# A change to a kernel

A Trainium2 kernel in Tile. Each change is traced through the code before it is run; then its result is given, and at the end why.

## The inputs

From the reference program:

~~~python
D_MODEL = 1024
BATCH = 1
SEQ = 256
DEPTH = 2
CHUNK = 64
MEM_LEN = 256
Q_BLOCK = 128
N_MIXERS = 2
DA_HEADS = 6
DA_HEAD_DIM = 64
DA_WIDTH = DA_HEADS * 2 * DA_HEAD_DIM
HG_HEADS = 6
HG_KEY_DIM = 128
HG_VAL_DIM = 128
HG_KEY_WIDTH = HG_HEADS * HG_KEY_DIM
HG_VAL_WIDTH = HG_HEADS * HG_VAL_DIM
MEM_HEADS = 4
MEM_HEAD_DIM = 64
MEM_WIDTH = MEM_HEADS * MEM_HEAD_DIM
MIX_WIDTH = DA_WIDTH + MEM_WIDTH
D_FF_DENSE = 2816
N_EXPERTS = 8
TOP_K = 2
D_FF_EXPERT = 3584
EPS = 1e-6
MASK_VALUE = -1e30
N_A = (DEPTH + 1) // 2
N_B = DEPTH // 2
F32 = jnp.float32
RET_HEADS = 4
RET_DK = 256
RET_DV = 512
RET_CHUNK = 128
MLA_HEADS = 8
MLA_NOPE = 128
MLA_ROPE = 64
MLA_V = 128
MLA_Q_RANK = 256
MLA_KV_RANK = 256
ATTN_Q_BLOCK = 128
MOBA_HEADS = 16
MOBA_DH = D_MODEL // MOBA_HEADS
MOBA_BLOCK = 256
MOBA_TOPK = 3
MOBA_Q_CHUNK = 32
ROPE_THETA = 10000.0
LN_EPS = 1e-5
RMS_EPS = 1e-6
NEG = -1e30
DN_ALPHA = (2.0 * DEPTH) ** 0.25
DN_BETA = (8.0 * DEPTH) ** -0.25
N_ODD = DEPTH // 2
def setup_inputs(seed=0):
    out = dict(first_inputs(seed))
    for name, value in second_inputs(seed + 1).items():
        if name != "x":
            out[name + "_2"] = value
    for name, value in third_inputs(seed + 2).items():
        if name != "x":
            out[name + "_3"] = value
    return out
def setup_inputs(seed=0):
    import zlib
    import numpy as np
    out = dict(_drawn_inputs(seed))
    spreads = {}
    factors = {'a_mem_norm': 8.0,
     'b_out_norm': 3.324,
     'b_mem_norm': 8.0,
     'q_norm_even_2': 8.0,
     'kv_norm_even_2': 8.0,
     'norm_post_3': 2.958,
     'mlstm_conv_b_3': 2.692}
    for name, (base, spread) in spreads.items():
        noise = np.random.default_rng([zlib.crc32(name.encode()), seed]).standard_normal(out[name].shape)
        drawn = base * np.exp(spread * noise) if base else spread * noise
        out[name] = __import__('jax').numpy.asarray(drawn.astype(out[name].dtype))
    for name, factor in factors.items():
        out[name] = (out[name] * factor).astype(out[name].dtype)
    return out
~~~

## The kernel

This version passes the check below. Parts that the changes do not touch are left out, as marked.

~~~python
import math
from contextlib import ExitStack
import numpy as np
import concourse.bass as bass
import concourse.tile as tile
from concourse import mybir
from concourse._compat import with_exitstack
F32 = mybir.dt.float32
FR = mybir.dt.float32r
BF = mybir.dt.bfloat16
I32 = mybir.dt.int32
U32 = mybir.dt.uint32
U8 = mybir.dt.uint8
AF = mybir.ActivationFunctionType
ALU = mybir.AluOpType
AX = mybir.AxisListType
MUL, ADD, SUB, MAX, MIN = ALU.mult, ALU.add, ALU.subtract, ALU.max, ALU.min
P = 128
S = 256
D = 1024
NEG = -1e30
def f32(a):
    return np.ascontiguousarray(a, dtype=np.float32)
def constants():
# ... lines 25 to 33 left out
    for h in (64, 32, 16, 8, 4, 2, 1):
# ... lines 35 to 37 left out
        second = (i % (2 * h)) >= h
        lo = np.where(second, ref, i)[None, :]
        hi = np.where(second, i, ref)[None, :]
        lev.append((s_ > lo) & (s_ <= hi))
        sel.append(((seg[:, None] == seg[None, :]) & ~second[:, None])[:, second])
    sel.append(np.eye(P) > 0)
    suffix = i[:, None] > i[None, :]
    prefix = i[:, None] <= i[None, :]
# ... lines 46 to 64 left out
class Kern:
    def __init__(self, ctx, tc, ins, cst, out):
        self.ctx, self.tc, self.nc = ctx, tc, tc.nc
        self.i, self.c, self.out = ins, cst, out
        nc = self.nc
        self.V, self.A, self.G, self.T = nc.vector, nc.scalar, nc.gpsimd, nc.tensor
        self.n = 0
        mk = lambda name, bufs, **k: ctx.enter_context(tc.tile_pool(name=name, bufs=bufs, **k))
        self.cp = mk("cp", 1)
        self.xp = mk("xp", 1)
        self.wp = mk("wp", 1)
        self.kp = mk("kp", 1)
        self.sm = mk("sm", 4)
        self.tp = mk("tp", 1)
        self.ps = mk("ps", 1, space=bass.MemoryType.PSUM)
        self.NRAW, self.NHI, self.NLO, self.NK, self.NW = 3, 3, 3, 4, 5
        self.XM = 1
        self.x = self.xp.tile([P, 2, D], F32, name="x")
        self.added, self.turn = (None, 0), 0
        self.later, self.pace, self.spreading = [], 0, False
        self.setup()
    def spread(self, n):
        if not self.spreading:
            self.spreading = True
            for _ in range(min(n, len(self.later))):
                self.later.pop(0)()
            self.spreading = False
    def nm(self, s="t"):
        self.n += 1
        return f"{s}{self.n}"
    def small(self, n, dtype=F32, tag=None):
        return self.sm.tile([P, n], dtype, name=self.nm("s"), tag=tag or f"s{n}", bufs=6)
    def w2(self, shape=(P, 512), dtype=F32, tag="w2", bufs=None):
        return self.tp.tile(list(shape), dtype, name=self.nm("w"), tag=tag, bufs=bufs or self.NW)
    def bank(self, tag, shape=(P, 512), dtype=F32):
        return self.ps.tile(list(shape), dtype, name=self.nm("p"), tag="mm" if tag == "mm" else "q", bufs=4)
    def load(self, dst, src, eng=None):
        (eng or self.nc.sync).dma_start(dst, src)
    def const(self, name, pool=None, shape=None, dtype=F32):
        t = (pool or self.cp).tile(list(shape or self.c[name].shape), dtype, name=self.nm("c"))
        self.load(t, self.c[name])
        return t
    def bcast(self, src, n, pool, eng=None):
        t = pool.tile([P, n], F32, name=self.nm("b"))
        self.load(t, bass.AP(tensor=src.tensor, offset=src.offset, ap=[[0, P], [1, n]]), eng)
        return t
    def setup(self):
        self.ident = self.const("ident")
        self.gains = {}
        self.mem = self.load_mem()
    def load_mem(self):
        mem = self.big("kl", (P, 2, D))
        for m in range(2):
            self.load(mem[:, m], self.i["mem"][0, m * P:(m + 1) * P, :])
        return mem
    def columns(self, specs, pool=None):
        pool = pool or self.cp
        rows = 0
        groups, cur = [], []
        for key, ap, n in specs:
            if rows + n > P:
                groups.append(cur)
                cur, rows = [], 0
            cur.append((key, ap, n, rows))
            rows += n
        groups.append(cur)
        for g in groups:
            tot = g[-1][3] + g[-1][2]
# ... lines 133 to 137 left out
            t = pool.tile([P, tot], F32, name=self.nm("g"))
# ... lines 139 to 141 left out
    def rsq(self, v, scale=1.0, eps=0.0, mk=None):
        V = self.V
        n = v.shape[1]
        h, y, t = (mk() if mk else self.small(n, tag=f"r{n}") for _ in range(3))
        V.tensor_scalar(y, v, float(scale), float(eps), op0=MUL, op1=ADD)
        V.tensor_scalar(h, y, -0.5, None, op0=MUL)
        V.tensor_scalar(y.bitcast(I32), y.bitcast(I32), 1, None, op0=ALU.arith_shift_right)
        V.tensor_scalar(y.bitcast(I32), y.bitcast(I32), -1.0, float(0x5F3759DF), op0=MUL, op1=ADD)
        for _ in range(3):
            if n == 1:
                V.scalar_tensor_tensor(t, y, y, h, op0=MUL, op1=MUL)
            else:
                V.tensor_tensor(t, y, y, MUL)
                V.tensor_tensor(t, t, h, MUL)
            V.scalar_tensor_tensor(y, t, 1.5, y, op0=ADD, op1=MUL)
        return y
    def sumsq(self, x, w):
        ss = self.small(2)
        for m in range(2):
            junk = self.w2((P, w), BF)
            self.A.activation(junk, x[:, m, :w], AF.Square, accum_out=ss[:, m:m + 1])
        return ss
    def ktile(self):
        a = self.kp.tile([P, 8, S], FR, name=self.nm("kh"), tag="kh", bufs=self.NK)
        b = self.kp.tile([P, 8, S], FR, name=self.nm("kl"), tag="kl", bufs=self.NK)
        return a, b
    def big(self, which, shape, dtype=F32):
        return self.kp.tile(list(shape), dtype, name=self.nm("big"), tag=which, bufs=self.NK)
    def to_k(self, src, nk, kt, k0=0, gain=None, bias=None, scale=1.0):
        hi, lo = kt
        step = 1 if gain is not None else 2
        for k in range(0, nk, step):
            kk = min(step, nk - k)
            pt = self.bank("tp")
            pv = pt.rearrange("p (k t) -> p k t", t=S)
            for j in range(kk):
                for m in range(2):
                    self.T.transpose(pv[:, j, m * P:(m + 1) * P], src[:, m, (k + j) * P:(k + j + 1) * P], self.ident)
            h, l = hi[:, k0 + k:k0 + k + kk], lo[:, k0 + k:k0 + k + kk]
            if bias is not None:
                f = self.w2((P, S), tag="w1", bufs=2)
                if k % 2:
                    self.A.activation(f, pv[:, 0], AF.Identity, scale=gain[:, k:k + 1], bias=bias[:, k:k + 1])
                else:
                    self.V.tensor_scalar(f, pv[:, 0], gain[:, k:k + 1], bias[:, k:k + 1], op0=MUL, op1=ADD)
                self.A.activation(h[:, 0], f, AF.Copy)
                self.V.tensor_tensor(l[:, 0], f, h[:, 0].bitcast(F32), SUB)
            elif gain is not None:
                g = gain[:, k:k + 1]
                self.A.activation(h[:, 0], pv[:, 0], AF.Copy, scale=g)
                self.V.scalar_tensor_tensor(l[:, 0], pv[:, 0], g, h[:, 0].bitcast(F32), op0=MUL, op1=SUB)
            elif scale != 1.0:
                self.A.activation(h, pv[:, :kk], AF.Copy, scale=scale)
                self.V.scalar_tensor_tensor(l, pv[:, :kk], scale, h.bitcast(F32), op0=MUL, op1=SUB)
            else:
                self.A.activation(h, pv[:, :kk], AF.Copy)
                self.V.tensor_tensor(l, pv[:, :kk], h.bitcast(F32), SUB)
    def slot(self):
        pool, n = self.added
        self.turn = (self.turn + 1) % (self.NRAW + n)
        if self.turn < n:
            return pool.tile([P, 2048], F32, name=self.nm("raw"), tag="raw", bufs=n)
        return self.wp.tile([P, 2048], F32, name=self.nm("raw"), tag="raw", bufs=self.NRAW)
    def plain(self, parts, nk, w):
        raw = self.slot()
        rv = raw[:, :nk * w].rearrange("p (k c) -> p k c", k=nk)
        at = 0
        for ap in parts:
            wi = ap.shape[1]
            self.load(rv[:, :, at:at + wi], ap.rearrange("(k p) c -> p k c", p=P))
            at += wi
        return raw
    def weights(self, parts, nk, w):
        n = nk * w
        raw = self.plain(parts, nk, w)[:, :n]
        hi = self.wp.tile([P, 2048], FR, name=self.nm("whi"), tag="whi", bufs=self.NHI)[:, :n]
        lo = self.wp.tile([P, 2048], FR, name=self.nm("wlo"), tag="wlo", bufs=self.NLO)[:, :n]
        self.A.activation(hi, raw, AF.Copy)
        self.V.tensor_tensor(lo, raw, hi.bitcast(F32), SUB)
        self.spread(self.pace)
        return hi.rearrange("p (k c) -> p k c", k=nk), lo.rearrange("p (k c) -> p k c", k=nk)
    def linear(self, kts, nkt, parts, w, ms=((0, P), (P, P)), bias=None, k_first=0):
        out = [self.bank("mm") for _ in ms]
        step = max(1, min(nkt, 2048 // w))
        if bias is not None:
            for o, (a, n) in zip(out, ms):
                self.T.matmul(o[:n, :w], self.ones2[:, :n], bias, start=True, stop=False)
        for k0 in range(0, nkt, step):
            nk = min(step, nkt - k0)
            wh, wl = self.weights([ap[k0 * P:(k0 + nk) * P, :] for ap in parts], nk, w)
            for o, (a, n) in zip(out, ms):
                for k in range(nk):
                    kh, kl = kts[(k0 + k) // 8]
                    kk = (k0 + k) % 8
                    first, last = k0 + k == 0 and bias is None, k0 + k == nkt - 1
                    self.T.matmul(o[:n, :w], kh[:, kk, a:a + n], wh[:, k], start=first, stop=False)
                    self.T.matmul(o[:n, :w], kh[:, kk, a:a + n], wl[:, k], start=False, stop=False)
                    self.T.matmul(o[:n, :w], kl[:, kk, a:a + n], wh[:, k], start=False, stop=last)
        return out
    def linear_fm(self, kt, ap):
        wh, wl = self.weights([ap], 8, S)
        o = self.bank("mm", (P, 2, S))
        for b in range(2):
            sl = slice(b * P, (b + 1) * P)
            for k in range(8):
                self.T.matmul(o[:, b], wh[:, k, sl], kt[0][:, k], start=(k == 0), stop=False)
                self.T.matmul(o[:, b], wh[:, k, sl], kt[1][:, k], start=False, stop=False)
                self.T.matmul(o[:, b], wl[:, k, sl], kt[0][:, k], start=False, stop=(k == 7))
        return o
    def split_bias(self):
        b = self.w2((120, 124))
        hi = self.w2((120, 124), FR, tag="w1", bufs=2)
        self.load(b, self.i["b_in_3"][0].rearrange("(r c) -> r c", r=120))
        self.V.tensor_copy(hi, b)
        self.V.tensor_tensor(b, b, hi.bitcast(F32), SUB)
        dp = self.ctx.enter_context(self.tc.tile_pool(name="dp", bufs=1, space=bass.MemoryType.DRAM))
        self.brow = dp.tile([2, 14880], F32, name="brow")
        self.load(self.brow[0].rearrange("(r c) -> r c", r=120), hi.bitcast(F32))
        self.load(self.brow[1].rearrange("(r c) -> r c", r=120), b)
    def bias_rows(self, cols):
        r = self.p3.tile([2, 512], FR, name=self.nm("br"), tag="br", bufs=2)
        at = 0
        for c, w in cols:
            self.load(r[:, at:at + w].bitcast(F32), self.brow[:, c:c + w])
            at += w
        return r[:, :at]
    def residual(self, kts, nkt, W):
        for n in range(2):
            o = self.linear(kts, nkt, [W[:, n * 512:(n + 1) * 512]], 512)
            for m in range(2):
                xs = self.x[:, m, n * 512:(n + 1) * 512]
                self.V.tensor_tensor(xs, xs, o[m], ADD)
    def softmax_rows(self, s, G, p, sums):
        nb = self.small(G)
        self.V.tensor_reduce(nb, s, AX.X, MAX, negate=True)
        for g in range(G):
            self.A.activation(p[:, g], s[:, g], AF.Exp, bias=nb[:, g:g + 1], accum_out=sums[:, g:g + 1])
    def causal(self, m, heads, po, dv, sums):
        nk = P * (m + 1)
        G = 512 // nk
        T = self.T
        for h0 in range(0, len(heads), G):
            hs = heads[h0:h0 + G]
            n = len(hs)
            s = self.bank("at", (P, G, nk))
            for j, (qk, _) in enumerate(hs):
                for i, (q, k) in enumerate(qk):
                    T.matmul(s[:, j], q[:, m * P:(m + 1) * P], k[:, :nk], start=(i == 0), stop=False)
                T.matmul(s[:, j, m * P:], self.identb, self.causal_b, start=False, stop=True)
            p = self.w2((P, G, nk))
            self.softmax_rows(s[:, :n], n, p, sums[:, h0:h0 + n])
            pT = self.transposed([p[:, j, k * P:(k + 1) * P] for j in range(n) for k in range(m + 1)])
# ... lines 294 to 318 left out
    def transposed(self, blocks, eng=None, bufs=None, tag="w2"):
        pt = self.bank("tp", (P, 4, P))
        for j, b in enumerate(blocks):
            self.T.transpose(pt[:, j], b, self.ident)
        t = self.w2((P, 4, P), tag=tag, bufs=bufs)
        n = len(blocks)
        if eng == "A":
            self.A.activation(t[:, :n], pt[:, :n], AF.Copy)
        else:
            self.V.tensor_copy(t[:, :n], pt[:, :n])
        return t
    def mem_side(self, pool, gain, W):
        mem = self.mem or self.load_mem()
        self.mem = None
        r = self.rsq(self.sumsq(mem, D), 1.0 / D, 1e-6)
# ... lines 334 to 337 left out
        v = pool.tile([P, 2, S], F32, name=self.nm("mv"))
# ... lines 339 to 341 left out
        kT = pool.tile([P, 2, S], F32, name=self.nm("mkT"))
        self.fm(kk, 2, kT)
        return kT, v
    def fm(self, src, nb, dst, scale=None, offs=None):
        offs = offs or [b * P for b in range(nb)]
        for b0 in range(0, nb, 2):
            n = min(2, nb - b0)
            pt = self.bank("tp")
            pv = pt.rearrange("p (k t) -> p k t", t=S)
            for b in range(n):
                for m in range(2):
                    self.T.transpose(pv[:, b, m * P:(m + 1) * P], src[:, m, offs[b0 + b]:offs[b0 + b] + P], self.ident)
            if scale is None:
                self.V.tensor_copy(dst[:, b0:b0 + n], pv[:, :n])
            else:
                self.A.activation(dst[:, b0:b0 + n], pv[:, :n], AF.Copy, scale=scale)
    def block1_mix_a(self):
        I, V, A, T, tc = self.i, self.V, self.A, self.T, self.tc
        with tc.tile_pool(name=self.nm("pa"), bufs=1) as pool:
            W = I["a_w_in"][0]
            self.added = (pool, 1)
            kT_m, v_m = self.mem_side(pool, "a_mem_norm", I["a_w_mem_kv"][0])
            for m in range(2):
                self.load(self.x[:, m], I["x"][0, m * P:(m + 1) * P, :])
            dist = self.const("dist", pool)
            lv = pool.tile([P, 4, 64], F32, name="lamv")
# ... lines 368 to 375 left out
            neglam = pool.tile([P, 1], F32, name="neglam")
            V.tensor_tensor(neglam, le[:, 1:2], le[:, 0:1], SUB)
            V.tensor_scalar(neglam, neglam, -0.2, None, op0=ADD)
            sub = self.bcast(I["a_subln"], 128, pool)
# ... lines 380 to 387 left out
            qm = pool.tile([P, 2, S], F32, name=self.nm("qm"))
            for m in range(2):
                A.activation(qm[:, m], o[m][:, :S], AF.Copy, scale=rq[:, m:m + 1])
            qmT = pool.tile([P, 2, S], F32, name=self.nm("qmT"))
            self.fm(qm, 2, qmT)
            om = pool.tile([P, 2, S], F32, name=self.nm("om"))
            self.mem_attention(kT_m, v_m, qmT, om, 0)
            self.to_k(om, 2, ck, 6)
            for g in range(3):
                cat = pool.tile([P, 2, S], F32, name=self.nm("cat"), tag="cat", bufs=1)
                qk = [pool.tile([P, 2, S], F32, name=self.nm("qk"), tag=f"qk{j}", bufs=1) for j in range(2)]
                qkT = [pool.tile([P, 2, S], F32, name=self.nm("qkT"), tag=f"qkT{j}", bufs=2) for j in range(2)]
                v = pool.tile([P, 2, S], F32, name=self.nm("v"), tag="v", bufs=2)
                for j in range(3):
                    c0 = 768 * j + S * g
                    o = self.linear([xk], 8, [W[:, c0:c0 + S]], S)
                    t = v if j == 2 else qk[j]
                    for m in range(2):
                        A.activation(t[:, m], o[m][:, :S], AF.Copy, scale=(rq if j == 0 else rstd)[:, m:m + 1])
                    if j < 2:
                        self.fm(qk[j], 2, qkT[j])
                qT, kT = qkT
                for m in range(2):
                    nk = P * (m + 1)
                    sb = self.big("kh" if m == 0 else "kl", (P, 2, 2, S))
                    for j in range(2):
                        s = self.bank("at", (P, 2, S))
                        sl = slice(64 * j, 64 * j + 64)
                        for h in range(2):
                            T.matmul(s[:, h, :nk], qT[sl, h, m * P:(m + 1) * P], kT[sl, h, :nk], start=True, stop=True)
                        for h in range(2):
                            slope = 2.0 ** (-8.0 * (2 * g + h + 1) / 6)
                            V.scalar_tensor_tensor(sb[:, h, j, :nk], dist[:, m, :nk], -slope, s[:, h, :nk],
                                                   op0=MUL, op1=ADD)
                    po = self.bank("at")
                    r0 = self.small(2, tag="r0")
                    nb, sums = self.small(4), self.small(4)
                    for h in range(2):
                        V.tensor_reduce(nb[:, 2 * h:2 * h + 2], sb[:, h, :, :nk], AX.X, MAX, negate=True)
                        for j in range(2):
                            A.activation(sb[:, h, j, :nk], sb[:, h, j, :nk], AF.Exp, bias=nb[:, 2 * h + j:2 * h + j + 1],
                                         accum_out=sums[:, 2 * h + j:2 * h + j + 1])
                    r = self.small(4)
# ... lines 431 to 433 left out
                    for h in range(2):
                        cf = self.small(1)
                        V.scalar_tensor_tensor(cf, sums[:, 2 * h:2 * h + 1], neglam, r[:, 2 * h + 1:2 * h + 2],
                                               op0=MUL, op1=MUL)
                        V.scalar_tensor_tensor(aa[:, h, :nk], sb[:, h, 1, :nk], cf, sb[:, h, 0, :nk], op0=MUL, op1=ADD)
                    aT = self.transposed([aa[:, h, k * P:(k + 1) * P] for h in range(2) for k in range(m + 1)])
                    for h in range(2):
# ... lines 441 to 445 left out
            self.residual([ck], 8, I["a_w_out"][0])
            self.added = (None, 0)
    def head_rms(self, po, H, r0, gain, dst, gate=None):
        V, A = self.V, self.A
        ss = self.small(H)
        for h in range(H):
            junk = self.w2((P, P), BF, tag="w1", bufs=2)
            A.activation(junk, po[:, h * P:(h + 1) * P], AF.Square, accum_out=ss[:, h:h + 1])
        if r0 is not None:
            V.tensor_tensor(ss, ss, r0, MUL)
            V.tensor_tensor(ss, ss, r0, MUL)
        f = self.rsq(ss, 1.0 / P, 1e-6)
        if r0 is not None:
            V.tensor_tensor(f, f, r0, MUL)
        for h in range(H):
            V.scalar_tensor_tensor(dst[:, h * P:(h + 1) * P], po[:, h * P:(h + 1) * P], f[:, h:h + 1],
                                   gain if gate is None else gate[:, h * P:(h + 1) * P], op0=MUL, op1=MUL)
    def block1_dense(self):
        I, V, A = self.i, self.V, self.A
        W, Wd = I["dense_w_gate_up"][0], I["dense_w_down"][0]
        F = 2816
        xk = self.ktile()
        self.to_k(self.x, 8, xk, gain=self.gains["dense_norm"])
        rstd = self.rsq(self.sumsq(self.x, D), 1.0 / D, 1e-6)
        hk = [self.ktile() for _ in range(3)]
        with self.tc.tile_pool(name=self.nm("pd"), bufs=1) as pool:
            self.later, self.pace = self.adaptive(pool), 1
            self.swiglu([xk], W, F, rstd, hk, ((0, P), (P, P)))
            self.residual(hk, F // P, Wd)
            self.spread(len(self.later))
            self.pace = 0
    def swiglu(self, kts, W, F, rstd, hk, ms):
        V, A, T = self.V, self.A, self.T
        f = 0
        while f < F:
            w = min(512, F - f)
            nb = w // P
            go = self.linear(kts, 8, [W[:, f:f + w]], w, ms)
            uo = self.linear(kts, 8, [W[:, F + f:F + f + w]], w, ms)
            for m, (a, n) in enumerate(ms):
                sg = self.w2((P, 512))
                sc = 1.0 if rstd is None else rstd[:n, m:m + 1]
                A.activation(sg[:n, :w], go[m][:n, :w], AF.Silu, scale=sc)
                V.scalar_tensor_tensor(sg[:n, :w], uo[m][:n, :w], sc, sg[:n, :w], op0=MUL, op1=MUL)
                pt = self.bank("tp", (P, 4, P))
                for b in range(nb):
                    T.transpose(pt[:, b, :n], sg[:n, b * P:(b + 1) * P], self.ident[:n, :n])
                k0 = f // P
                b = 0
                while b < nb:
                    kt, kk = hk[(k0 + b) // 8], (k0 + b) % 8
                    e = min(nb - b, 8 - kk)
                    h, l = kt[0][:, kk:kk + e, a:a + n], kt[1][:, kk:kk + e, a:a + n]
                    A.activation(h, pt[:, b:b + e, :n], AF.Copy)
                    V.tensor_tensor(l, pt[:, b:b + e, :n], h.bitcast(F32), SUB)
                    b += e
            f += w
    def block1_mix_b(self):
        I, V, A, T, G, tc = self.i, self.V, self.A, self.T, self.G, self.tc
        with tc.tile_pool(name=self.nm("pb"), bufs=1) as pool:
            W = I["b_w_in"][0]
            stage = self.big("kh", (P, 2, 8, P))
            self.load(stage, self.c["levels"])
            levels = self.big("kl", (P, 2, 8, P), FR)
            V.tensor_copy(levels, stage)
            stage = self.big("kh", (P, 7 * 64 + P))
            self.load(stage, self.c["levsel"])
            levsel = pool.tile([P, 7 * 64 + P], U8, name="levsel")
# ... lines 514 to 534 left out
            qm = pool.tile([P, 2, S], F32, name=self.nm("qm"), tag="q")
# ... lines 536 to 539 left out
            V.scalar_tensor_tensor(kk, fz, 0.0, ln, op0=MAX, op1=ADD)
            V.scalar_tensor_tensor(fz, fz, 0.0, ln, op0=MIN, op1=SUB)
            A.activation(kk, kk, AF.Exp, scale=-1.0)
            fh = self.big("kh", (P, 2, 768), FR)
            fl = pool.tile([P, 2, 768], FR, name="fl")
            A.activation(fh, fz, AF.Copy)
            V.tensor_tensor(fl, fz, fh.bitcast(F32), SUB)
            qmT = pool.tile([P, 2, S], F32, name=self.nm("qmT"), tag="qT", bufs=2)
            self.fm(qm, 2, qmT)
            om = pool.tile([P, 2, S], F32, name=self.nm("om"), tag="cat")
            self.mem_attention(kT_m, v_m, qmT, om, 0)
            self.to_k(om, 2, ck, 6)
            for g in range(3):
                c0 = S * g
                q = pool.tile([P, 2, S], F32, name=self.nm("q"), tag="q", bufs=1)
                v = pool.tile([P, 2, S], F32, name=self.nm("v"), tag="v", bufs=2)
                gt = pool.tile([P, 2, S], F32, name=self.nm("gt"), tag="gt", bufs=1)
# ... lines 557 to 568 left out
                qT = pool.tile([P, 2, S], F32, name=self.nm("qT"), tag="qT", bufs=2)
                kT = pool.tile([P, 2, S], F32, name=self.nm("kT"), tag="kT", bufs=2)
                self.fm(q, 2, qT)
                self.fm(kk[:, :, c0:c0 + S], 2, kT)
                cat = pool.tile([P, 2, S], F32, name=self.nm("cat"), tag="cat", bufs=1)
                ats = []
                for h in range(2):
                    at = pool.tile([P, 3, P], F32, name=self.nm("at"), tag="at", bufs=2)
                    ats.append(at)
                    V.memset(at, 0.0)
                    fs = slice(c0 + h * P, c0 + (h + 1) * P)
                    for half in range(2):
                        e = pool.tile([P, 2, 4, P], F32, name=self.nm("e"), tag="e", bufs=2)
                        for m in range(2):
                            d = self.bank("at", (P, 4, P))
                            for f in (fh, fl):
                                T.matmul(d, f[:, m, fs], levels[:, m, 4 * half:4 * half + 4], start=f is fh, stop=f is fl)
                            A.activation(e[:, m], d, AF.Exp)
                        s = self.bank("at", (P, 2, 4, 64))
                        lv = range(4 * half, min(4 * half + 4, 7))
                        for l in lv:
                            w = 64 >> l
                            cut = lambda t: t.rearrange("p m (s a b) -> p m s a b", a=2, b=w)
                            el = e[:, :, l % 4]
                            ev, kv, qv = cut(el), cut(kT[:, h].rearrange("p (m t) -> p m t", m=2)), cut(qT[:, h].rearrange("p (m t) -> p m t", m=2))
# ... lines 594 to 613 left out
                for h, at in enumerate(ats):
                    hs = slice(h * P, (h + 1) * P)
                    T.matmul(po[0][:, hs], at[:, 0], v[:, 0, hs], start=True, stop=True)
                    T.matmul(po[1][:, hs], at[:, 2], v[:, 0, hs], start=True, stop=False)
                    T.matmul(po[1][:, hs], at[:, 1], v[:, 1, hs], start=False, stop=True)
                for m in range(2):
                    self.head_rms(po[m], 2, None, None, cat[:, m], gate=gt[:, m])
                self.to_k(cat, 2, ck, 2 * g)
            self.residual([ck], 8, I["b_w_out"][0])
    def moe(self):
        I, V, A, T, G, tc = self.i, self.V, self.A, self.T, self.G, self.tc
        E, F = 8, 3584
        with tc.tile_pool(name=self.nm("pe"), bufs=1) as pool:
            tri = self.const("tri", pool)
            iota = self.const("iota", pool)
            rt = pool.tile([P, 8, E], F32, name="router")
# ... lines 630 to 646 left out
            sel = pool.tile([P, 2, E], F32, name="sel")
            cmb = pool.tile([P, 2, E], F32, name="cmb")
            for m in range(2):
# ... lines 650 to 655 left out
                df, e2, pr = self.small(1), self.small(1), self.small(2)
                V.tensor_tensor(df, mx[:, 1:2], mx[:, 0:1], SUB)
                A.activation(e2, df, AF.Exp)
                V.tensor_scalar(pr[:, 0:1], e2, 1.0, None, op0=ADD)
# ... lines 660 to 667 left out
            rk = pool.tile([P, 2, E], F32, name="rank")
            pr = self.bank("tp")
            T.matmul(pr[:, :E], tri[:, 2], sel[:, 0], start=True, stop=True)
            T.matmul(pr[:, E:2 * E], tri[:, 3], sel[:, 0], start=True, stop=False)
            T.matmul(pr[:, E:2 * E], tri[:, 2], sel[:, 1], start=False, stop=True)
            V.tensor_copy(rk, pr[:, :2 * E].rearrange("p (m e) -> p m e", m=2))
            pc = self.bank("tp")
            for m in range(2):
                T.matmul(pc[:, :E], tri[:, 3], sel[:, m], start=(m == 0), stop=(m == 1))
            most, mi = self.small(1), self.small(1, I32, tag="most")
            V.tensor_reduce(most, pc[:, :E], AX.X, MAX)
            V.tensor_copy(mi, most)
            t = self.big("kh", (P, 2, D))
            th, tl = (pool.tile([P, 2, D], FR, name=self.nm("t")) for _ in range(2))
            for m in range(2):
                V.scalar_tensor_tensor(t[:, m], self.x[:, m], rstd[:, m:m + 1], gr, op0=MUL, op1=MUL)
                A.activation(th[:, m], t[:, m], AF.Copy)
                V.tensor_tensor(tl[:, m], t[:, m], th[:, m].bitcast(F32), SUB)
            self.moe_state = (pool, th, tl, sel, cmb, rk, iota)
            self.added = (pool, self.XM)
            n = self.nc.values_load(mi[0:1, 0:1], min_val=0, max_val=S)
            self.expert_slots(0)
            with tc.If(n > P):
                self.expert_slots(P)
            self.added = (None, 0)
    def gather(self, e, base, out):
        V, A, T = self.V, self.A, self.T
        pool, th, tl, sel, cmb, rk, iota = self.moe_state
        def places():
            g = pool.tile([P, 2, 2, P], FR, name=self.nm("g"), tag="g", bufs=2)
            for m in range(2):
                for j in range(2):
                    V.tensor_scalar(g[:, m, j], iota[:, base:base + P], rk[:, m, e + j:e + j + 1], sel[:, m, e + j:e + j + 1],
                                    op0=ALU.is_equal, op1=MUL)
            out["g"], out["x"] = g, self.ktile()
        def columns(k):
            g, (hi, lo) = out["g"], out["x"]
            pt = self.bank("tp", (P, 2, S))
            for j, t in enumerate((th, tl)):
                for m in range(2):
                    T.matmul(pt[:, j], t[:, m, k * P:(k + 1) * P], g[:, m].rearrange("p a b -> p (a b)"),
                             start=(m == 0), stop=(m == 1))
            A.activation(hi[:, k], pt[:, 0], AF.Copy)
            V.tensor_copy(lo[:, k], pt[:, 1])
        def back(j):
            gf = out["g"].bitcast(F32)
            pt = self.bank("tp", (P, 4, P))
            for m in range(2):
                T.transpose(pt[:, m], gf[:, m, j], self.ident)
            gT = pool.tile([P, 2, P], FR, name=self.nm("gT"), tag="gT", bufs=4)
            A.activation(gT, pt[:, :2], AF.Copy)
            pw = self.bank("tp")
            for m in range(2):
                T.matmul(pw[:, :1], gf[:, m, j], cmb[:, m, e + j:e + j + 1], start=(m == 0), stop=(m == 1))
            w = pool.tile([P, 1], F32, name=self.nm("ws"), tag="ws", bufs=4)
            V.tensor_copy(w, pw[:, :1])
            out["back", j] = gT, w
        return [places, *[lambda k=k: columns(k) for k in range(8)], *[lambda j=j: back(j) for j in range(2)]]
    def expert_slots(self, base):
        I, V, A, T, G = self.i, self.V, self.A, self.T, self.G
        E, F = 8, 3584
        got = {}
        for f in self.gather(0, base, got):
            f()
        for e in range(E):
            j = e % 2
            if j == 0:
                cur, got = got, {}
            elif e < E - 1:
                self.later += self.gather(e + 1, base, got)
            self.pace = 1
            W, Wd = I["moe_w_gate_up"][0, e], I["moe_w_down"][0, e]
            xk = tuple(t[:, :, j * P:(j + 1) * P] for t in cur["x"])
            gT, w = cur["back", j]
            hk = [self.ktile() for _ in range(2)]
            halves = [(a[:, :, s:s + P], b[:, :, s:s + P]) for a, b in hk for s in (0, P)]
            self.swiglu([xk], W, F, None, halves, ((0, P),))
            for n in range(2):
                o = self.linear(halves, F // P, [Wd[:, n * 512:(n + 1) * 512]], 512, ((0, P),))[0]
                yh, yl = self.w2(dtype=FR), self.w2(dtype=FR)
                A.activation(yh, o, AF.Copy, scale=w)
                V.scalar_tensor_tensor(yl, o, w, yh.bitcast(F32), op0=MUL, op1=SUB)
                def scatter(m, n=n, yh=yh, yl=yl, gT=gT):
                    o = self.bank("tp")
                    T.matmul(o, gT[:, m], yh, start=True, stop=False)
                    T.matmul(o, gT[:, m], yl, start=False, stop=True)
                    xs = self.x[:, m, n * 512:(n + 1) * 512]
                    V.tensor_tensor(xs, xs, o, ADD)
                self.later += [lambda m=m, f=scatter: f(m) for m in range(2)]
            if e == E - 1:
                self.spread(len(self.later))
        self.pace = 0
    def angles(self):
        I, V, A = self.i, self.V, self.A
        self.cos = self.bp.tile([P, 2, 160], F32, name="cos")
        self.sin = self.bp.tile([P, 2, 160], F32, name="sin")
# ... lines 764 to 788 left out
    def rotate(self, x1, x2, o1, o2, cos, sin, n, mk):
        V, G = self.V, self.G
        t1, t2 = (mk(self.w2((P, n))) for _ in range(2))
        V.tensor_tensor(t1, x1, cos, MUL)
        V.tensor_tensor(t2, x2, sin, MUL)
        V.tensor_tensor(o1, t1, t2, SUB)
        t3, t4 = (mk(self.w2((P, n))) for _ in range(2))
        V.tensor_tensor(t3, x2, cos, MUL)
        G.tensor_tensor(t4, x1, sin, MUL)
        V.tensor_tensor(o2, t3, t4, ADD)
    def gate(self, o, dst, scale):
        n = dst.shape[1]
        self.A.activation(dst, o, AF.Copy, scale=scale)
        th = self.w2((P, n))
        self.A.activation(th, dst, AF.Tanh, scale=0.5)
        self.V.scalar_tensor_tensor(dst, th, 1.0, dst, op0=ADD, op1=MUL)
    def block2_even(self):
        I, V, A, T, G, tc = self.i, self.V, self.A, self.T, self.G, self.tc
        W = I["w_in_even_2"][0]
        fn = self.big("kl", (P, D))
        self.load(fn, bass.AP(tensor=I["final_norm"].tensor, offset=I["final_norm"].offset, ap=[[0, P], [1, D]]))
        with tc.tile_pool(name=self.nm("pv"), bufs=1) as pool:
            f4 = lambda *sh: pool.tile([P, *sh], F32, name=self.nm("f"), tag="f4", bufs=6)
            f2 = lambda *sh: pool.tile([P, *sh], F32, name=self.nm("f"), tag="f2", bufs=4)
            xk = self.ktile()
            self.to_k(self.x, 8, xk, gain=self.gains["final_norm"])
            rstd = pool.tile([P, 2], F32, name="rstd")
# ... lines 816 to 826 left out
            for w in (384, 352, 352):
                o = self.linear([xk], 8, [W[:, at:at + w]], w)
                for m in range(2):
                    c = 64 if at == 6656 else 0
                    if c:
                        A.activation(kpe[:, m, 64:], o[m][:, :64], AF.Copy, scale=rstd[:, m:m + 1])
# ... lines 833 to 840 left out
            rl = pool.tile([P, 4], F32, name="rl")
# ... lines 842 to 849 left out
            self.rotate(kpe[:, :, 64:96], kpe[:, :, 96:128], kpe[:, :, 0:32], kpe[:, :, 32:64], cp, sp, 64,
                        lambda t: t.rearrange("p (m e) -> p m e", m=2))
            V.memset(kpe[:, :, 64:], 0.0)
            kpT = f2(1, S)
            self.fm(kpe, 1, kpT)
            ckc = self.ktile()
            for hf in range(2):
                q = pool.tile([P, 2, 768], F32, name=self.nm("q"), tag="q6", bufs=1)
# ... lines 858 to 870 left out
                qv = q.rearrange("p m (h e) -> p m h e", e=192)
                bc = lambda t: t.unsqueeze(2).to_broadcast([P, 2, 4, 32])
                self.rotate(qv[:, :, :, 128:160], qv[:, :, :, 160:192], qpe[:, :, :, 0:32], qpe[:, :, :, 32:64],
                            bc(cp), bc(sp), 256, lambda t: t.rearrange("p (m h e) -> p m h e", m=2, h=4))
                qT, kT, qpT = f4(4, S), f4(4, S), f4(4, S)
                self.fm(q, 4, qT, offs=[192 * h for h in range(4)])
# ... lines 877 to 879 left out
                for m in range(2):
                    heads = [([(qT[:, h], kT[:, h]), (qpT[:, h], kpT[:, 0])],
                              lambda k, h=h: kv[:, k, 256 * h + P:256 * (h + 1)]) for h in range(4)]
                    po = self.bank("at")
                    sums, r = self.small(4), self.small(4)
# ... lines 885 to 892 left out
            dec = pool.tile([P, 4, 2, P], F32, name="decay")
# ... lines 894 to 897 left out
            for h in range(4):
# ... lines 899 to 904 left out
                for m in range(2):
# ... lines 906 to 908 left out
                    self.rotate(pr[:, :, :, 0], pr[:, :, :, 1], ro[:, m, :, :P], ro[:, m, :, P:], cb, sb, S,
                                lambda t: t.rearrange("p (a e) -> p a e", a=2))
                qT, kT = f2(2, S), f2(2, S)
                rv = ro.rearrange("p m a e -> p m (a e)")
# ... lines 913 to 929 left out
                for m in range(2):
                    po = self.bank("at")
                    if m == 0:
                        T.matmul(po, a[:, 0], v[:, 0], start=True, stop=True)
                    else:
                        T.matmul(po, a[:, 1], v[:, 0], start=True, stop=False)
                        T.matmul(po, a[:, 2], v[:, 1], start=False, stop=True)
                    st, mv = self.small(6), self.small(2)
                    V.bn_stats(st, po)
# ... lines 939 to 948 left out
    def deep_residual(self, kts, nkt, W):
        alpha = 4.0 ** 0.25
        for n in range(2):
            o = self.linear(kts, nkt, [W[:, n * 512:(n + 1) * 512]], 512)
            for m in range(2):
                xs = self.x[:, m, n * 512:(n + 1) * 512]
                self.V.scalar_tensor_tensor(xs, xs, alpha, o[m], op0=MUL, op1=ADD)
    def post_norm(self, i, split=True):
        I, V = self.i, self.V
# ... lines 958 to 961 left out
        for m in range(2):
# ... lines 963 to 967 left out
            f = self.rsq(mv[:, 1:2], 1.0, 1e-5)
            V.scalar_tensor_tensor(xm, xm, mv[:, 0:1], gb[:, 0], op0=SUB, op1=MUL)
            V.scalar_tensor_tensor(xm, xm, f, gb[:, 1], op0=MUL, op1=ADD)
        if split:
            xk = self.ktile()
            self.to_k(self.x, 8, xk)
            return xk
    def block2_odd(self, xk):
        I, V, A, T, G, tc = self.i, self.V, self.A, self.T, self.G, self.tc
        W = I["w_in_odd_2"][0]
        with tc.tile_pool(name=self.nm("po"), bufs=1) as pool:
            f4 = lambda *sh: pool.tile([P, *sh], F32, name=self.nm("f"), tag="f4", bufs=6)
            qz = [pool.tile([P, 4, S], F32, name=f"qz{j}") for j in range(2)]
# ... lines 981 to 983 left out
            cp, sp = self.cos[:, :, 128:], self.sin[:, :, 128:]
            bc = lambda t: t.unsqueeze(2).to_broadcast([P, 2, 8, 32])
            for g in range(2):
                rot = []
                for j in range(2):
# ... lines 989 to 991 left out
                    for m in range(2):
                        A.activation(t[:, m], o[m], AF.Copy, scale=0.125 if j == 0 else 1.0)
                    tv = t.rearrange("p m (h e) -> p m h e", e=64)
                    rv = r.rearrange("p m (h e) -> p m h e", e=64)
                    self.rotate(tv[:, :, :, :32], tv[:, :, :, 32:], rv[:, :, :, :32], rv[:, :, :, 32:], bc(cp), bc(sp), 512,
                                lambda t: t.rearrange("p (m h e) -> p m h e", m=2, h=8))
                    rot.append(r)
                kT = f4(4, S)
                self.fm(rot[1], 4, kT)
# ... lines 1001 to 1016 left out
                for m in range(2):
                    heads = [([(qz[h % 2][:, h // 2], kT[:, h // 2])], lambda k, h=h: v[:, k, 64 * h:64 * (h + 1)])
                             for h in range(8)]
                    po = self.bank("at")
# ... lines 1021 to 1028 left out
            self.deep_residual([ck], 8, I["w_out_odd_2"][0])
        return self.post_norm(1, split=False)
    def early(self):
        I = self.i
        self.identb = self.cp.tile([P, P], BF, name="identb")
# ... lines 1034 to 1036 left out
        self.causal_b = self.cp.tile([P, P], BF, name="causalb")
        self.V.tensor_copy(self.causal_b, cz)
        self.ones2 = self.cp.tile([2, P], FR, name="ones2")
        self.V.memset(self.ones2.bitcast(F32), 1.0)
        b = I["b_in_3"][0]
        W = I["mlstm_conv_w_3"][0]
# ... lines 1043 to 1054 left out
    def adaptive(self, pool):
        I, V, T = self.i, self.V, self.T
        c = self.gains["c"]
        self.ada = self.bp.tile([P, 24], F32, name="ada")
        one = self.bp.tile([P, 1], F32, name="one")
        V.memset(one, 1.0)
        sums = {}
        def add(n, k):
            w = pool.tile([P, 2, D], F32, name=self.nm("wa"), tag="wa", bufs=2)
            self.load(w, I["w_ada_3"][0][k * P:(k + 2) * P, n * D:(n + 1) * D].rearrange("(k p) c -> p k c", p=P))
            if k == 0:
                sums[n] = pool.tile([P, D], F32, name=self.nm("sa"), tag="sa", bufs=2)
                V.tensor_scalar(sums[n], w[:, 0], c[:, 0:1], None, op0=MUL)
            for j in range(2):
                if k + j:
                    V.scalar_tensor_tensor(sums[n], w[:, j], c[:, k + j:k + j + 1], sums[n], op0=MUL, op1=ADD)
        def total(n):
            pt = self.bank("tp")
            for j in range(8):
                T.matmul(pt[:, j:j + 1], sums[n][:, j * P:(j + 1) * P], one, start=True, stop=True)
            ad = self.ada[:, 8 * n:8 * n + 8]
            V.tensor_tensor(ad, pt[:, :8], self.gains["b_ada"][:, 8 * n:8 * n + 8], ADD)
            if n == 1:
                V.scalar_tensor_tensor(ad, ad, 1.0, self.gains["norm_pre"], op0=ADD, op1=MUL)
            elif n == 2:
                V.tensor_tensor(ad, ad, self.gains["norm_post"], MUL)
        out = []
        for n in range(3):
            out += [lambda n=n, k=k: add(n, k) for k in range(0, 8, 2)] + [lambda n=n: total(n)]
        return out
    def tm(self, c0, w, more=()):
        I = self.i
        cols = [(c0, w), *more]
        bias = self.bias_rows(cols)
        return self.linear([self.hk], 8, [I["w_in_3"][0][:, a:a + n] for a, n in cols], sum(n for _, n in cols), bias=bias)
    def branch(self, i, yk, mk=None):
        I, V, A, G = self.i, self.V, self.A, self.G
# ... lines 1092 to 1106 left out
    def block3(self):
        I, V, A, T, tc = self.i, self.V, self.A, self.T, self.tc
# ... lines 1109 to 1116 left out
        with tc.tile_pool(name=self.nm("p3"), bufs=1) as self.p3:
# ... lines 1118 to 1160 left out
    def mlstm(self):
        I, V, A, T, G, pool = self.i, self.V, self.A, self.T, self.G, self.p3
        f4 = lambda *sh: pool.tile([P, *sh], F32, name=self.nm("f"), tag="f4", bufs=3)
        f2 = lambda *sh: pool.tile([P, *sh], F32, name=self.nm("f"), tag="f2", bufs=4)
        tri = pool.tile([P, 4, P], F32, name="tri3")
# ... lines 1166 to 1168 left out
        wt = pool.tile([P, 3, 4, P], F32, name="wt", tag="wt", bufs=1)
        em = pool.tile([P, 2, 4], F32, name="em")
        ci = pool.tile([P, 4, 259], F32, name="ci")
# ... lines 1172 to 1174 left out
        for h in range(4):
            gt, v = f2(2, S), f2(2, S)
            nq = pool.tile([P, S], F32, name=self.nm("nq"), tag="nq", bufs=2)
# ... lines 1178 to 1237 left out
    def mlstm_weights(self, o, tri, wt, em):
        V, A, T, pool = self.V, self.A, self.T, self.p3
        ig, lf, t = (pool.tile([P, 2, 4], F32, name=self.nm("ig")) for _ in range(3))
# ... lines 1241 to 1244 left out
        A.activation(t, t, AF.Exp, scale=-1.0)
        A.activation(t, t, AF.Ln, bias=1.0)
        V.scalar_tensor_tensor(lf, lf, 0.0, t, op0=MIN, op1=SUB)
# ... lines 1248 to 1252 left out
        bs = pool.tile([P, 4, 4], F32, name="bs")
        V.tensor_copy(bs, pb)
        c = pool.tile([P, 3, 4], F32, name="cs")
# ... lines 1256 to 1258 left out
        mx = pool.tile([P, 3, 4], F32, name="mxs")
# ... lines 1260 to 1275 left out
        A.activation(em, em, AF.Exp, scale=-1.0)
# ... lines 1277 to 1280 left out
    def conformer_in(self):
        I, V, A, G, pool = self.i, self.V, self.A, self.G, self.p3
        W = I["w_in_3"][0]
        bb, cb = self.gains["b_b"], self.gains["dw_b"]
        dw = pool.tile([P, 248], F32, name="dw")
        V.tensor_scalar(dw[:, :128], self.gains["dw0"], 0.5, None, op0=MUL)
        V.tensor_scalar(dw[:, 128:], self.gains["dw1"], 0.5, None, op0=MUL)
        hb = pool.tile([P, 8], F32, name="hb")
# ... lines 1289 to 1291 left out
        def tap(k, t):
            s, w = 30 - t, dw[:, 8 * t + k:8 * t + k + 1]
            if s == 0:
                V.tensor_scalar(u[:, k], ui[:, k], w, cb[:, k:k + 1], op0=MUL, op1=ADD)
            else:
                V.scalar_tensor_tensor(u[:, k, s:], ui[:, k, :S - s], w, u[:, k, s:], op0=MUL, op1=ADD)
# ... lines 1298 to 1308 left out
    def conformer_out(self, u):
        I, V, A, T = self.i, self.V, self.A, self.T
        W = I["w_in_3"][0]
# ... lines 1312 to 1347 left out
    def nsa_in(self):
        I, V, A, T, G, pool = self.i, self.V, self.A, self.T, self.G, self.p3
        W = I["w_in_3"][0]
        f4 = lambda *sh: pool.tile([P, *sh], F32, name=self.nm("f"), tag="f4", bufs=3)
        f2 = lambda *sh: pool.tile([P, *sh], F32, name=self.nm("f"), tag="f2", bufs=4)
        N = 15
# ... lines 1354 to 1356 left out
        for j in range(2):
# ... lines 1358 to 1376 left out
            w2 = pool.tile([P, 2, P], F32, name=self.nm("w2_"), tag="nq", bufs=2)
# ... lines 1378 to 1388 left out
            hT = pool.tile([P, 2, 30], F32, name=self.nm("hT"), tag="hT", bufs=2)
            V.tensor_scalar(hT, pt[:, :2, :30], 0.5, None, op0=MUL)
            pc = self.bank("tp")
            if j == 0:
                c = pool.tile([P, 30], F32, name="kcmp")
# ... lines 1394 to 1396 left out
            else:
                c = pool.tile([N, 2, P], F32, name="vcmp")
# ... lines 1399 to 1403 left out
        cqb = pool.tile([P, 8], F32, name="cqb")
# ... lines 1405 to 1422 left out
        ga = pool.tile([P, 2, 8, 3], F32, name="ga")
# ... lines 1424 to 1428 left out
    def nsa(self, kcmp, vcmp, qT, ks, v, ga):
        I, V, A, T, G, pool = self.i, self.V, self.A, self.T, self.G, self.p3
        f4 = lambda *sh: pool.tile([P, *sh], F32, name=self.nm("f"), tag="f4", bufs=3)
        N = 15
        cmask = pool.tile([P, 2, 2, 16], F32, name="cmask")
# ... lines 1434 to 1462 left out
        def full(g, m, hc, w):
            gsl = ga[:, m, 4 * g:4 * g + 4, :]
            heads = [([(qT[:, 4 * g + h], ks[w][:, g])],
                      lambda k: v[:, k, S * w + P * g:S * w + P * (g + 1)]) for h in range(4)]
            po = self.bank("at")
            sums, r = self.small(4), self.small(4)
            self.causal(m, heads, po, P, sums)
            V.reciprocal(r, sums)
            V.tensor_tensor(r, r, gsl[:, :, 1 + w], MUL)
            for h in range(4):
                hs = slice(h * P, (h + 1) * P)
                V.scalar_tensor_tensor(hc[:, m, hs], po[:, hs], r[:, h:h + 1], hc[:, m, hs], op0=MUL, op1=ADD)
        def gated(g, hc, z):
            for m in range(2):
                G.tensor_tensor(hc[:, m], hc[:, m], z[:, m], MUL)
            if g == 0:
                yk.append(self.ktile())
            self.to_k(hc, 4, yk[0], 4 * g, scale=0.5)
        for g in range(2):
            at = {}
            def first(g=g, at=at):
                at["hc"] = f4(2, 512)
                z = at["z"] = pool.tile([P, 2, 512], F32, name=self.nm("z"), tag="wt", bufs=1)
                o = self.tm(10784 + 512 * g, 512)
                for m in range(2):
                    A.activation(z[:, m], o[m], AF.Tanh, scale=0.5)
                    V.scalar_tensor_tensor(z[:, m], z[:, m], 1.0, o[m], op0=ADD, op1=MUL)
# ... lines 1490 to 1496 left out
    def start(self):
        I = self.i
        self.columns([("a_mem_norm", I["a_mem_norm"], 8), ("a_norm_mix", I["a_norm_mix"], 8)])
    def finish(self):
        self.load(self.out[0].rearrange("(m p) d -> p m d", p=P), self.x)
    def run(self, phases=None):
# ... lines 1503 to 1505 left out
        with tc.tile_pool(name="bp", bufs=1) as self.bp:
# ... lines 1507 to 1518 left out
            if do("3") and not do("d"):
                with tc.tile_pool(name="pd", bufs=1) as pool:
# ... lines 1521 to 1534 left out
_INS = ['x', 'mem', 'a_norm_mix', 'a_w_in', 'a_lam_q1', 'a_lam_k1', 'a_lam_q2', 'a_lam_k2', 'a_subln', 'a_mem_norm',
# ... lines 1536 to 1542 left out
@with_exitstack
def tile_three_blocks(ctx, tc, ins, consts, out):
    Kern(ctx, tc, ins, consts, out).run()
def kernel(**inputs):
# ... lines 1547 to 1550 left out
    def dram(name, a):
        arrays[name] = a
        return nc.dram_tensor(name, a.shape, mybir.dt.from_np(a.dtype), kind="ExternalInput").ap()
    ins = {n: dram(f"in_{n}_dram", np.ascontiguousarray(inputs[n])) for n in _INS}
    consts = {n: dram(f"const_{n}_dram", a) for n, a in constants().items()}
    out = nc.dram_tensor("out_0_dram", (1, S, D), F32, kind="ExternalOutput").ap()
# ... lines 1557 to 1561 left out
~~~

## The check

Each version is built for the chip and then run in the instruction-level simulator with its race detector on. The run must end, and the outputs must be finite and agree with the reference within bounds. A version can fail by a data race, a semaphore race, a deadlock, NaN or inf, wrong values, a read of memory that it has not written, or a refusal by the build. The simulator fills memory that was never written with NaN and refuses most reads of bytes that still belong to an earlier tile. Tile gives a tile its slot at its first write; tiles of one tag take their slots in the order in which the code first writes them, while other ready work may be reordered; a deadlock over slots is found when the kernel is built.

## Change 1, to the kernel above

~~~diff
--- before.py
+++ after.py
@@ -80,7 +80,7 @@
         self.NRAW, self.NHI, self.NLO, self.NK, self.NW = 3, 3, 3, 4, 5
         self.XM = 1
         self.x = self.xp.tile([P, 2, D], F32, name="x")
-        self.added, self.turn = (None, 0), 0
+        self.added, self.turn, self.ahead, self.only = (None, 0), 0, [], False
         self.later, self.pace, self.spreading = [], 0, False
         self.setup()
     def spread(self, n):
@@ -199,11 +199,11 @@
     def slot(self):
         pool, n = self.added
         self.turn = (self.turn + 1) % (self.NRAW + n)
-        if self.turn < n:
+        if self.turn < n or self.only:
             return pool.tile([P, 2048], F32, name=self.nm("raw"), tag="raw", bufs=n)
         return self.wp.tile([P, 2048], F32, name=self.nm("raw"), tag="raw", bufs=self.NRAW)
-    def plain(self, parts, nk, w):
-        raw = self.slot()
+    def plain(self, parts, nk, w, slot=None):
+        raw = slot if slot is not None else self.slot()
         rv = raw[:, :nk * w].rearrange("p (k c) -> p k c", k=nk)
         at = 0
         for ap in parts:
@@ -211,13 +211,18 @@
             self.load(rv[:, :, at:at + wi], ap.rearrange("(k p) c -> p k c", p=P))
             at += wi
         return raw
+    def split(self, raw):
+        n = raw.shape[1]
+        hi = self.wp.tile([P, 2048], FR, name=self.nm("whi"), tag="whi", bufs=self.NHI)[:, :n]
+        lo = self.wp.tile([P, 2048], FR, name=self.nm("wlo"), tag="wlo", bufs=self.NLO)[:, :n]
+        a=self.A.activation(hi, raw, AF.Copy)
+        b=self.V.tensor_tensor(lo, raw, hi.bitcast(F32), SUB)
+        if 800<self.n<2400 and (self.n<920 or self.n>2315): print("SPLIT", self.n, a.ins.name, b.ins.name)
+        return hi, lo
     def weights(self, parts, nk, w):
         n = nk * w
-        raw = self.plain(parts, nk, w)[:, :n]
-        hi = self.wp.tile([P, 2048], FR, name=self.nm("whi"), tag="whi", bufs=self.NHI)[:, :n]
-        lo = self.wp.tile([P, 2048], FR, name=self.nm("wlo"), tag="wlo", bufs=self.NLO)[:, :n]
-        self.A.activation(hi, raw, AF.Copy)
-        self.V.tensor_tensor(lo, raw, hi.bitcast(F32), SUB)
+        got = self.ahead.pop(0) if self.ahead else self.plain(parts, nk, w)[:, :n]
+        hi, lo = got if isinstance(got, tuple) else self.split(got)
         self.spread(self.pace)
         return hi.rearrange("p (k c) -> p k c", k=nk), lo.rearrange("p (k c) -> p k c", k=nk)
     def linear(self, kts, nkt, parts, w, ms=((0, P), (P, P)), bias=None, k_first=0):
@@ -686,9 +691,19 @@
             self.moe_state = (pool, th, tl, sel, cmb, rk, iota)
             self.added = (pool, self.XM)
             n = self.nc.values_load(mi[0:1, 0:1], min_val=0, max_val=S)
-            self.expert_slots(0)
+            W = I["moe_w_gate_up"][0, 0]
+            ahead = []
+            for j in range(5):
+                c, k = 512 * (j // 4) + F * (j // 2 % 2), 4 * (j % 2)
+                raw = self.wp.tile([P, 2048], F32, name=self.nm("raw"), tag="raw", bufs=self.NRAW)
+                self.plain([W[k * P:(k + 4) * P, c:c + 512]], 4, 512, raw)
+                ahead.append(self.split(raw) if j < 2 else raw)
+            self.only = True
             with tc.If(n > P):
                 self.expert_slots(P)
+            self.only = False
+            self.ahead = ahead
+            self.expert_slots(0)
             self.added = (None, 0)
     def gather(self, e, base, out):
         V, A, T = self.V, self.A, self.T
~~~

### Trace

1. Hunks in order.
 - `__init__` adds `self.ahead = []` and `self.only = False`.
 - `slot()` takes the moe pool's `raw` tag whenever `self.only` is set.
 - `plain` accepts a given slot.
 - `split` is the old hi/lo code (tags `whi`, `wlo`) plus a build-time `print`.
 - `weights` first pops `self.ahead`.
 - `moe` loads five chunks of expert 0 into tag `raw` of `wp`, splits two, runs `expert_slots(P)` under the `If` first, then `expert_slots(0)`.
 - No PSUM tag or shape changes.

2. New names. `self.ahead` and `self.only` are set before `self.setup()`, so every reader finds them. With `ahead` empty, `weights` calls `plain(parts, nk, w)[:, :n]` and `split`, where `raw.shape[1]` equals n. Hi and lo come out with the same widths as before, on the same engines. This is the old path.

3. Do the five chunks match what `linear` asks for? In `swiglu` w = 512, `step = max(1, min(8, 2048 // 512))` = 4, so each call asks for k0 = 0 and 4. The requests are gate f=0 k=0, gate k=4, up column F k=0, up k=4, then gate f=512 k=0. The loop gives:
 - j=0: c=0, k=0.
 - j=1: c=0, k=4.
 - j=2: c=F·1=3584, k=0.
 - j=3: c=3584, k=4.
 - j=4: c=512·1+F·0=512, k=0.

 All five match, and the sixth request (f=512, k=4) goes through `plain`. The rows `W[k * P:(k + 4) * P, ...]` equal `ap[k0 * P:(k0 + nk) * P, :]`.

4. Who consumes the list? `ahead` stays a local during the `If`, so `weights` inside the body sees an empty `self.ahead` and loads its own chunks. `self.ahead = ahead` comes after the body. Entries 0 and 1 are tuples and bypass `split`; entries 2 to 4 are full 2048-column tiles, exactly n = 4·512. Nothing is left over after the fifth pop.

5. Slots of tag `raw` in `wp`, bufs 3. Tiles j=0 and j=1 are last read by their splits before the `If`, so two slots come back. Tiles j=2, 3 and 4 then occupy all three until after the `If`. Could the body wait for one of them? `if self.turn < n or self.only:` with n = XM = 1 sends every body load to the pool's single `raw` slot. Each such tile is released once its ACT and DVE readers are done, all inside the body. After the body, popping j=2 and splitting it frees a slot before the sixth chunk needs one. No cycle forms.

6. Slots of `whi` and `wlo`, bufs 3 each. Two of each hold j=0 and j=1 across the `If`, leaving one. `linear` in the body takes one hi and one lo per `weights`, and the matmuls that follow are their last readers, so one slot cycles: chunk 1 writes, PE reads, release, chunk 2 writes. The middle chunk and the forty-second do the same. The allocator hands out slots from a free pool, not by fixed rotation, so the held tiles do not block the fourth allocation. After the `If`, j=2 takes the free slot while the go matmuls release the others.

7. Could the scheduler place the body before the early splits? Tiles of one tag are first written in code order, so the body's `whi` writes come after the splits of j=0 and j=1. The body itself is a unit and cannot mix with outside work.

8. Among the other tags in the body: `g` 2, `gT` 4, `ws` 4, `kh`/`kl` 4. At most two gathered x pairs and two hk pairs live at once, which is four. Everything there is released inside the body, because `if e == E - 1:` runs all of `self.later`. The second `expert_slots` starts with an empty list, as the first does.

9. Order of the additions to `self.x`. `th`, `tl`, `rk`, `sel` and `cmb` are computed before, and neither call writes them. Slots below P and from P on add into `self.x`; swapping them only changes rounding order. `n` is loaded before the early chunks and is read at the `If`.

10. What crosses an untaken `If`? The early lo tiles and three DMA destinations are read only afterwards, and the early hi tiles are read by matmuls only afterwards. Might a wait inside a skipped body be counted as already met?
 - For PE, the first go matmul also reads `kh` columns that ACT writes after the `If`, and the gather matmuls before it read `g`, which DVE writes after the `If`. Those queues are strict FIFO, so a wait on those producers also covers the earlier splits.
 - For the ACT split of j=2, the wait is on a DMA issued before the `If`; Tile must keep that wait on the skipped path. Tile takes on all semaphores, conditional blocks included. No printed line of the kernel withholds this dependency, and the Trainium skill does not say how a skipped branch settles it.

11. The print. `a.ins.name` is evaluated only when `self.n` lies in the listed windows, seemingly those around the `If`. It emits no instruction, and its attribute is not settled by printed code. It does mark the boundary as something under inspection.

12. Left out: part of `moe` (router, `cmb`) and of other phases; none of their printed surroundings use the changed names except through `weights`. PSUM groups are unchanged, and there is no space growth: the pool's `raw` tag already existed with one slot.

13. Forecast. Chunk order, slot counts and values all close. The riskiest access is ACT's read of raw j=2 after a possibly skipped `If`, whose DMA was issued before it; it closes on the tracked write by `self.load(rv[...])` into that same tile. A fault there would show as a data race. On the printed lines the version is expected to pass, with real doubt at that boundary.

Verdict before the run: it passes the check (chance of passing: 52 in 100).

### Result

The version deadlocked.

~~~text
DeadlockException: Deadlock detected!
Tile raw2328_12386 (needed by I-12387, InstDMACopy from kernel.py::102) is waiting for a slot of tag 'raw' of pool 'wp' (bufs=3); all of that tag's slots are held by raw871_4915, raw872_4917, raw873_4919.
Tile whi899_5012 (needed by I-4921, BassTileConditionalBlock from kernel.py::702) is waiting for a slot of tag 'whi' of pool 'wp' (bufs=3); only 2 of that tag's slots are held (by whi866_4905, whi869_4911), but this control-flow block can't start until as many are free as its body uses.
If the tiles on a line above must be live at the same time, raise bufs= for their tag or give some of them another tag.
  line 1572, in kernel: with tile.TileContext(nc) as tc:
~~~

## Trying a fix

The block of `with tc.If(n > P)` cannot start: it needs as many free `whi` slots as its body uses. The body makes more than three `whi` tiles, so all three must be free, but whi866 and whi869 are held. They come from `ahead.append(self.split(raw) if j < 2 else raw)`, the line at fault, and their matmuls run only in `expert_slots(0)`, after the block. `wlo` is held likewise. Raw871, raw872 and raw873 are j=2 to 4, also unread until then, so raw2328 waits behind the same block. This repair leaves no `whi` or `wlo` tile live at the block. Here the early chunks therefore stay unsplit, and the three `raw` slots of `wp` hold only three. `only` already keeps the body off `wp`'s `raw`.

~~~diff
--- before.py
+++ after.py
@@ -694,9 +694,9 @@
             W = I["moe_w_gate_up"][0, 0]
             ahead = []
-            for j in range(5):
+            for j in range(3):
                 c, k = 512 * (j // 4) + F * (j // 2 % 2), 4 * (j % 2)
                 raw = self.wp.tile([P, 2048], F32, name=self.nm("raw"), tag="raw", bufs=self.NRAW)
                 self.plain([W[k * P:(k + 4) * P, c:c + 512]], 4, 512, raw)
-                ahead.append(self.split(raw) if j < 2 else raw)
+                ahead.append(raw)
             self.only = True
             with tc.If(n > P):
~~~

Only three `raw` tiles of `wp` now cross the block, and its body uses none of that tag, so every `whi` and `wlo` slot can be free at its start. After it, the pops match gate k=0, gate k=4 and up k=0; each split frees a slot for later loads. No space is added. Left are another tag held at the block that the first message hid, and the wait on early loads past a possibly skipped body. Chance of passing: 82 in 100.

The patched version passed the check.

The run confirms that with no `whi` or `wlo` tile held at the block the build finds no slot deadlock, and that values and races pass; the patched version was not run on a chip. The patch cures the fault for the check. It gives up two of the five early chunk loads and both early splits. The tuple branch in `weights` is now unused, and the `print` stays.

## Why change 1 failed

The rule that decides the case comes from the message: this control-flow block can't start until as many slots of the tag are free as its body uses. The body makes 336 `whi` tiles, 8 experts with 42 `weights` calls each, so it uses all 3 slots of the tag. Before the change `self.expert_slots(0)` preceded the block, so no hi or lo tile spanned it.

On a chip. The build stops while the instructions are being ordered, so no program exists and nothing reaches a chip.

The trace in hindsight. Step 6 went wrong. It counted "leaving one" correctly, then let the body live on it: "one slot cycles", and "the held tiles do not block the fourth allocation". That assumes that the body takes slots one at a time, like unrolled code. Step 7 had the contrary fact, "The body itself is a unit and cannot mix with outside work", but used it only for order.

The printed code showed both ends: two split tuples made before `tc.If`, and `self.ahead = ahead` after it, with `bufs=self.NHI` equal to 3. Comparing the slots free at entry with the slots the body uses would have shown the deadlock.

Step 5's "No cycle forms" fails because it presumed that the block is passed. Steps 10 and 13 put the risk on a wait across the skipped branch and named a data race as its sign; the patched version still has three early loads across the block and passed, though the printed result does not show whether its run skipped the body. Step 13's "Chunk order, slot counts and values all close" is false for the slot counts. The chunk indices of step 3 recount correctly.

To carry over. When work is hoisted above a Tile `If` and its tiles are read only below it, subtract the slots they hold per tag from `bufs` and compare with the slots the body uses, at most `bufs`: if fewer are left, the block cannot start. A rotation count inside the body is not enough.
